# A change to a kernel

A Trainium2 kernel in Tile. Each change is traced through the code before it is run; then its result is given, and at the end why.

## The inputs

From the reference program:

~~~python
D_MODEL = 1024
BATCH = 1
SEQ = 256
DEPTH = 2
DIFF_QK_DIM = 64
DIFF_V_DIM = 2 * DIFF_QK_DIM
N_DIFF_HEADS = (D_MODEL // 2) // DIFF_V_DIM
DIFF_WIDTH = N_DIFF_HEADS * DIFF_V_DIM
SG_GROUP_DIM = 128
N_SG_GROUPS = (D_MODEL // 2) // SG_GROUP_DIM
SG_WIDTH = N_SG_GROUPS * SG_GROUP_DIM
MIX_WIDTH = DIFF_WIDTH + SG_WIDTH
CHUNK = 128
QK_COLS = N_DIFF_HEADS * 2 * DIFF_QK_DIM
IN_COLS = 2 * QK_COLS + DIFF_WIDTH + 2 * SG_WIDTH
ROPE_THETA = 10000.0
Q_BLOCK = 128
N_EXPERT_GROUPS = 4
EXPERTS_PER_GROUP = 8
N_EXPERTS = N_EXPERT_GROUPS * EXPERTS_PER_GROUP
TOP_K_IN_GROUP = 2
D_EXPERT = 512
DEEPNORM_ALPHA = (2.0 * DEPTH) ** 0.25
DEEPNORM_BETA = (8.0 * DEPTH) ** -0.25
LN_EPS = 1e-5
ADA_SCALE = 0.1
kernel_name = "hymba_diffattn_sgmlp_hmoe_deepnorm"
~~~

The reference program's inputs, by name, type and shape:

~~~text
x: float32 [1, 256, 1024]
c: float32 [1, 1024]
w_ada: float32 [2, 1024, 6144]
b_ada: float32 [2, 6144]
w_in: float32 [2, 1024, 2560]
lambda_q1: float32 [2, 64]
lambda_k1: float32 [2, 64]
lambda_q2: float32 [2, 64]
lambda_k2: float32 [2, 64]
subln_g: float32 [2, 128]
sg_ln_g: float32 [2, 4, 128]
sg_ln_b: float32 [2, 4, 128]
w_spatial: float32 [2, 4, 128, 128]
b_spatial: float32 [2, 4, 128]
w_out: float32 [2, 1024, 1024]
ln1_g: float32 [2, 1024]
ln1_b: float32 [2, 1024]
w_group: float32 [2, 1024, 4]
b_group: float32 [2, 4]
w_router: float32 [2, 4, 1024, 8]
b_router: float32 [2, 4, 8]
w_gate: float32 [2, 32, 1024, 512]
w_up: float32 [2, 32, 1024, 512]
w_down: float32 [2, 32, 512, 1024]
ln2_g: float32 [2, 1024]
ln2_b: float32 [2, 1024]
~~~

## The kernel

This version passes the check below. Parts that the changes do not touch are left out, as marked.

~~~python
import math
from contextlib import ExitStack
import concourse.bass as bass
import concourse.tile as tile
from concourse import mybir
from concourse._compat import with_exitstack
F32 = mybir.dt.float32
BF16 = mybir.dt.bfloat16
I32 = mybir.dt.int32
AF = mybir.ActivationFunctionType
ALU = mybir.AluOpType
AX = mybir.AxisListType
PSUM = bass.MemoryType.PSUM
P = 128
SLOTS = 64
RING = 16
EPS = 1e-5
LNEXP = "natural_log_exp_and_others"
# ... lines 19 to 27 left out
):
    nc = tc.nc
    V, S, G, T = nc.vector, nc.scalar, nc.gpsimd, nc.tensor
    L = w_in.shape[0]
    D = x.shape[2]
    NT = x.shape[1]
    NTC = NT // P
    KD = D // P
    DE = w_gate.shape[3]
    KF = DE // P
    NE = w_gate.shape[1]
    NG = w_group.shape[2]
    EG = NE // NG
    NQ = NE // 4
    H = 4
# ... lines 43 to 45 left out
    ring = ctx.enter_context(tc.tile_pool(name="ring", bufs=RING))
    const = ctx.enter_context(tc.tile_pool(name="const", bufs=1))
    small = ctx.enter_context(tc.tile_pool(name="small", bufs=2))
    rows = ctx.enter_context(tc.tile_pool(name="rows", bufs=2))
    pa = ctx.enter_context(tc.tile_pool(name="pa", bufs=2, space=PSUM))
    py = ctx.enter_context(tc.tile_pool(name="py", bufs=2, space=PSUM))
    pm = ctx.enter_context(tc.tile_pool(name="pm", bufs=2, space=PSUM))
    stream = []
    def add(key, src):
        stream.append((key, src))
    def add_k(keys_srcs):
        for hf in range(2):
            for key, w in keys_srcs:
                add(key + (hf,), w.rearrange("(p k) f -> p k f", k=KD)[:, 4 * hf:4 * hf + 4, :])
    def add_ada(l, qs):
        add_k([(("ada", l, q), w_ada[l][:, q * 512:(q + 1) * 512]) for q in qs])
    def add_in(l, secs):
        for s in secs:
            add_k([(("in", l, s), w_in[l][:, s * 512:(s + 1) * 512])])
    def add_out(l):
        for hf in (1, 0):
            for h in range(2):
                add(("out", l, h, hf), w_out[l][hf * 512:(hf + 1) * 512, h * 512:(h + 1) * 512]
                    .rearrange("(k p) f -> p k f", p=P))
    def add_experts(l):
        for e in range(0, NE, 2):
            for nm, w in (("gate", w_gate), ("up", w_up)):
                add_k([((nm, l, e + j), w[l, e + j]) for j in (0, 1)])
            for h in range(2):
                for j in (0, 1):
                    add(("down", l, e + j, h), w_down[l, e + j][:, h * 512:(h + 1) * 512]
                        .rearrange("(k p) f -> p k f", p=P))
    Q_, K_, V_, U_, VS_ = 0, 1, 2, 3, 4
    for l in range(L):
        if l == 0:
            for q in range(4):
                add_ada(0, [q])
            add_in(l, [Q_])
# ... lines 84 to 96 stand in the diff
    pos = {"issued": 0, "done": 0}
    def pump(limit=RING):
        while pos["issued"] < len(stream) and pos["issued"] - pos["done"] < limit:
            key, src = stream[pos["issued"]]
            t = ring.tile([P, 4 * 512], F32, tag="w", name="w_" + "_".join(map(str, key)))
            v = t.rearrange("p (k f) -> p k f", k=4)
            nc.sync.dma_start(v, src)
            held[key] = v
            pos["issued"] += 1
    def done(*keys):
        done_keys.update(keys)
        while pos["done"] < len(stream) and stream[pos["done"]][0] in done_keys:
            held.pop(stream[pos["done"]][0])
            pos["done"] += 1
        pump()
    cT = const.tile([P, KD], F32, name="cT")
# ... lines 113 to 120 stand in the diff
    badac = const.tile([P, L, 6, KD], F32, name="badac")
    nc.sync.dma_start(badac, b_ada.rearrange("l (s p k) -> p l s k", s=6, k=KD))
    cos = const.tile([P, NTC, 32], F32, name="cos")
# ... lines 124 to 129 stand in the diff
    G.affine_select(ident, ident, pattern=[[-1, P]], base=0, channel_multiplier=1,
                    compare_op=ALU.not_equal, fill=1.0)
    identb = const.tile([P, P], BF16, name="identb")
    V.tensor_copy(identb, ident)
    maskb = const.tile([P, P], BF16, name="maskb")
    G.memset(maskb, 0.0)
    G.affine_select(maskb, maskb, pattern=[[-1, P]], base=0, channel_multiplier=1,
                    compare_op=ALU.is_ge, fill=-3.0e37)
    onesb = const.tile([P, P], BF16, name="onesb")
    G.memset(onesb, 1.0)
    upper = const.tile([P, P], BF16, name="upper")
    G.memset(upper, 1.0)
    G.affine_select(upper, upper, pattern=[[1, P]], base=0, channel_multiplier=-1,
                    compare_op=ALU.is_gt, fill=0.0)
    ones = const.tile([1, P], F32, name="ones")
    G.memset(ones, 1.0)
    iota = const.tile([P, SLOTS], F32, name="iota")
    G.iota(iota, pattern=[[1, SLOTS]], base=-int(OFF), channel_multiplier=0,
           allow_small_or_imprecise_dtypes=True)
    desc = const.tile([P, 8], F32, name="desc")
# ... lines 150 to 156 stand in the diff
    rw = const.tile([NROW, D], F32, name="rw")
    rws = const.tile([NROW, 1], F32, name="rws")
    G.memset(rws, ALPHA)
    for r in (R_LN2G + L - 1, R_LN2B + L - 1):
        G.affine_select(rws, rws, pattern=[[0, 1]], base=-r, channel_multiplier=1,
                        compare_op=ALU.not_equal, fill=1.0)
    G.affine_select(rws, rws, pattern=[[0, 1]], base=R_ADA - 1, channel_multiplier=-1,
                    compare_op=ALU.is_ge, fill=1.0)
    sublnc = const.tile([P, L], F32, name="sublnc")
    brt = const.tile([NG + NE, L], F32, name="brt")
    selg = const.tile([P, 2], F32, name="selg")
    for i in range(2):
        V.tensor_tensor(selg[:, i:i + 1], ident[:, 64 * i:64 * i + 1], ident[:, 64 * i + 32:64 * i + 33], op=ALU.add)
    wrs = [const.tile([P, KD, NG + NE], F32, name=f"wr{l}") for l in range(L)]
# ... lines 171 to 173 left out
    def lam_init(l):
        return 0.8 - 0.6 * math.exp(-0.3 * l)
    def setup_loads(fp):
        dma(rw[R_LN1G:R_LN1G + L], ln1_g)
        dma(rw[R_LN1B:R_LN1B + L], ln1_b)
        dma(rw[R_LN2G:R_LN2G + L], ln2_g)
        dma(rw[R_LN2B:R_LN2B + L], ln2_b)
        for l in range(L):
            dma(rw[R_ADA + 2 * l:R_ADA + 2 * l + 2], b_ada[l].rearrange("(s d) -> s d", s=6)[2::3])
        dma(rw[R_SG:R_SG + L, 0:512], sg_ln_g.rearrange("l g f -> l (g f)"))
        dma(rw[R_SG:R_SG + L, 512:1024], sg_ln_b.rearrange("l g f -> l (g f)"))
        dma(rw[R_BS:R_BS + 1], b_spatial.rearrange("(o l) g t -> o (l g t)", o=1))
        dma(sublnc, subln_g.rearrange("l (p o) -> p l o", o=1))
        dma(brt[0:NG], b_group.rearrange("l (g o) -> g l o", o=1))
        dma(brt[NG:NG + NE], b_router.rearrange("l g (e o) -> (g e) l o", o=1))
        for i, w in enumerate((ln1_g, ln1_b, ln2_g, ln2_b)):
            dma(lncol[:, i], w.rearrange("l (p k) -> p l k", k=KD))
        for l in range(L):
            wsp = fp.tile([P, 4, P], F32, tag="e", name=f"wsp{l}")
            dma(wsp, w_spatial[l].rearrange("g t s -> t g s"))
            G.affine_select(wsp, wsp, pattern=[[0, 4], [-1, P]], base=0, channel_multiplier=1,
                            compare_op=ALU.is_ge, fill=0.0)
            stage["w", l] = wsp
        lst = fp.tile([1, 2, 512], F32, tag="zv", name="lamst")
        lamv = lst[:, 0, :].rearrange("o (l v f) -> o l v f", l=L, v=4)
        for i, w in enumerate((lambda_q1, lambda_k1, lambda_q2, lambda_k2)):
            dma(lamv[:, :, i, :], w.rearrange("(o l) f -> o l f", o=1))
        stage["lam"] = lst
        for l in range(L):
            st = fp.tile([P, 3 * P], F32, tag="aT", name=f"rst{l}")
            rg = st[:, 0:KD * NG].rearrange("p (k g) -> p k g", g=NG)
            dma(rg, w_group[l].rearrange("(p k) g -> p k g", k=KD))
            G.tensor_copy(wrs[l][:, :, 0:NG], rg)
            rr = st[:, P:P + KD * NE].rearrange("p (g k e) -> p g k e", g=NG, e=EG)
            dma(rr, w_router[l].rearrange("g (p k) e -> p g k e", k=KD))
            G.tensor_copy(wrs[l][:, :, NG:].rearrange("p k (g e) -> p g k e", g=NG), rr)
# ... lines 210 to 222 left out
        V.tensor_reduce(sm, pr, axis=AX.X, op=ALU.add)
# ... lines 224 to 229 left out
        ps = pm.tile([P, 512], F32, tag="m", name="lamps")
        T.matmul(ps[:, 0:L], ones, lr, start=True, stop=True)
        V.tensor_copy(lam, ps[:, 0:L])
    def spread(ps, r, c0, start, stop):
        T.matmul(ps, ident[0:NROW, r:r + 1].to_broadcast([NROW, P]), rw[:, c0:c0 + 512],
                 start=start, stop=stop)
# ... lines 236 to 244 left out
    def ada_cols(l, first, base, pool):
        ps = pa.tile([P, 512], F32, tag="a", name=f"ada{l}_{base}")
        for k in range(KD):
            for j in range(4):
                T.matmul(ps[32 * j:32 * j + 32], csw[:, k, :], held["ada", l, base + j, k // 4][:, k % 4, :],
                         start=(k == 0), stop=(k == KD - 1))
            if k % 4 == 3:
                done(*[("ada", l, base + j, k // 4) for j in range(4)])
        r = pool.tile([P, 512], F32, tag="t2", name=f"adar{l}_{first}")
        S.copy(r, ps)
        raw = small.tile([P, 2, KD], F32, tag="adaraw", name=f"adaraw{l}_{first}")
        for k0 in (0, 4):
            tp = pm.tile([64, 4, 2, 2, 32], F32, tag="m", name="adaT")
            for k in range(4):
                T.transpose(tp[:, k].rearrange("p w h c -> p (w h c)"), r[:, k0 + k::KD], ident)
            for h in range(2):
                V.tensor_copy(raw[64 * h:64 * h + 64, :, k0:k0 + 4].rearrange("p w k -> p k w"),
                              tp[:, :, :, h, 0])
        ada_add(l, first, raw)
# ... lines 264 to 273 left out
            r = pool.tile([P, 512], F32, tag="t2", name=f"adar{l}_{first}_{q}")
# ... lines 275 to 282 left out
    def gate_row(l, base, which, pool):
        ps = pa.tile([P, 512], F32, tag="a", name=f"gate{l}_{base}")
        row = ident[0:NROW, R_ADA + 2 * l + which // 3:R_ADA + 2 * l + which // 3 + 1].to_broadcast([NROW, 32])
        for i in range(2):
            T.matmul(ps[64 * i:64 * i + 32], row, rw[:, i * 512:(i + 1) * 512], start=True, stop=False)
        for k in range(0, KD, 2):
            for i in range(2):
                w = held["ada", l, base + i, k // 4]
                for j in range(2):
                    p0 = 64 * i + 32 * j
                    T.matmul(ps[p0:p0 + 32], csw[:, k + j, :], w[:, (k + j) % 4, :],
                             start=(k == 0 and j == 1), stop=(k == KD - 2))
            if k % 4 == 2:
                done(*[("ada", l, base + i, k // 4) for i in range(2)])
        r = pool.tile([P, 512], F32, tag="t2", name=f"gr{l}_{which}")
        S.copy(r, ps)
        full = rows.tile([P, D], F32, tag="row", name=f"gt{l}_{which}")
        for h in range(2):
            ps2 = pm.tile([P, 512], F32, tag="m", name="gtps")
            T.matmul(ps2, selg[:, h:h + 1].to_broadcast([P, P]), r, start=True, stop=True)
            V.tensor_scalar_add(full[:, h * 512:(h + 1) * 512], ps2, 1.0)
        return full
    def rescale_step(h, r, op):
        ps = pm.tile([P, 512], F32, tag="m", name="rsps")
        spread(ps, r, h * 512, True, True)
        for tci in range(NTC):
# ... lines 309 to 313 left out
    def affine_cols(l, sub):
        gc = small.tile([P, KD], F32, tag=f"gc{sub}", name=f"gc{l}_{sub}")
        bc = small.tile([P, KD], F32, tag=f"bc{sub}", name=f"bc{l}_{sub}")
        sh, sc = modc[:, l, 2 * sub, :], modc[:, l, 2 * sub + 1, :]
        V.tensor_scalar_add(gc, sc, 1.0)
        if sub == 0 and l == 0:
            V.tensor_copy(bc, sh)
            return gc, bc
        g, b = (lncol[:, 0, l], lncol[:, 1, l]) if sub else (lncol[:, 2, l - 1], lncol[:, 3, l - 1])
        V.tensor_tensor(bc, b, gc, op=ALU.mult)
        V.tensor_tensor(bc, bc, sh, op=ALU.add)
        V.tensor_tensor(gc, gc, g, op=ALU.mult)
        return gc, bc
    def rstd_of(dst, v, scale, shape, nm):
        ve = small.tile(shape, F32, tag="rs_v" + nm, name="rsv")
        V.tensor_scalar(ve, v, scale, EPS, op0=ALU.mult, op1=ALU.add)
        y = small.tile(shape, F32, tag="rs_y" + nm, name="rsy")
# ... lines 331 to 353 stand in the diff
            for k in range(4):
                T.transpose(ps[:, k, :], X[:, tci, kk + k, :], ident)
# ... lines 356 to 362 stand in the diff
    def section(l, s, tci):
        ps = pa.tile([P, 512], F32, tag="a", name=f"sec{l}_{s}_{tci}")
        for k in range(KD):
            T.matmul(ps, hT[:, k, tci * P:(tci + 1) * P], held["in", l, s, k // 4][:, k % 4, :],
                     start=(k == 0), stop=(k == KD - 1))
# ... lines 368 to 386 stand in the diff
        def rope(ps, which, tci):
            pv = ps.rearrange("t (m h f) -> t m h f", h=2, f=32)
            a = fp.tile([P, 8, 2, 32], F32, tag="t2", name="ropea")
            b = fp.tile([P, 8, 2, 32], F32, tag="t2", name="ropeb")
            cb = cos[:, tci, :].unsqueeze(1).to_broadcast([P, 16, 32])
            sb = sin[:, tci, :].unsqueeze(1).to_broadcast([P, 8, 32])
            V.tensor_tensor(a.rearrange("t m h f -> t (m h) f"), ps.rearrange("t (m f) -> t m f", f=32), cb,
                            op=ALU.mult)
            V.tensor_tensor(b[:, :, 0, :], pv[:, :, 1, :], sb, op=ALU.mult)
            V.tensor_tensor(b[:, :, 1, :], pv[:, :, 0, :], sb, op=ALU.mult)
            V.tensor_tensor(a[:, :, 0, :], a[:, :, 0, :], b[:, :, 0, :], op=ALU.subtract)
            V.tensor_tensor(a[:, :, 1, :], a[:, :, 1, :], b[:, :, 1, :], op=ALU.add)
            rq[which, tci] = a.rearrange("t m h f -> t (m h f)")
        def qk_T(which, tci):
            a = rq.pop((which, tci))
            ps = pm.tile([P, H, P], F32, tag="m", name="qkTps")
            for h in range(H):
                T.transpose(ps[:, h, :], a[:, h * P:(h + 1) * P], ident)
            S.copy(qk[:, which, :, tci * P:(tci + 1) * P], ps)
        zv = fp.tile([P, NTC, 512], F32, tag="zv", name="zv")
        def vs_part(tci):
# ... lines 408 to 424 stand in the diff
                for tci in range(NTC):
                    V.tensor_tensor(zv[:, tci, :], zv[:, tci, :], ps, op=op)
        kcols = [(0, P), (P, 3 * P)]
        es = {}
        def scores(h):
            s_ps = py.tile([P, 2, 512], F32, tag="s", name=f"s{h}")
            for qc in range(2):
                c0, c1 = kcols[qc]
                for m in range(2):
                    T.matmul(s_ps[:, m, c0:c1], qk[64 * m:64 * m + 64, 0, h, qc * P:(qc + 1) * P],
                             qk[64 * m:64 * m + 64, 1, h, 0:(qc + 1) * P], start=True, stop=True)
                for m in range(2):
                    T.matmul(s_ps[:, m, c1 - P:c1], identb, maskb, start=False, stop=True,
                             skip_group_check=True)
            mx = small.tile([P, 2, 2], F32, tag="mx", name="mx")
            e = fp.tile([P, 2, 3 * P], F32, tag="e", name=f"e{h}")
            sm = small.tile([P, 2, 2], F32, tag="smx", name="smx")
            for qc in range(2):
                c0, c1 = kcols[qc]
                V.tensor_reduce(mx[:, qc, :], s_ps[:, :, c0:c1], axis=AX.X, op=ALU.max)
            V.tensor_scalar_mul(mx, mx, -0.125)
            for qc in range(2):
                c0, c1 = kcols[qc]
                for m in range(2):
                    S.activation(e[:, m, c0:c1], s_ps[:, m, c0:c1], AF.Exp, scale=0.125,
                                 bias=mx[:, qc, m:m + 1], accum_out=sm[:, qc, m:m + 1])
            V.reciprocal(sm, sm)
            V.tensor_scalar_mul(sm[:, :, 1], sm[:, :, 1], lam[:, l:l + 1])
            for qc in range(2):
                c0, c1 = kcols[qc]
                V.tensor_scalar_mul(e[:, 0, c0:c1], e[:, 0, c0:c1], sm[:, qc, 0:1])
                V.scalar_tensor_tensor(e[:, 0, c0:c1], e[:, 1, c0:c1], sm[:, qc, 1:2], e[:, 0, c0:c1],
                                       op0=ALU.mult, op1=ALU.add)
            es[h] = e
        aTs = {}
        def a_T(h):
            e = es.pop(h)
            ps = pm.tile([P, 3, P], F32, tag="m", name="aTps")
            for i in range(3):
                T.transpose(ps[:, i, :], e[:, 0, i * P:(i + 1) * P], ident)
            t = fp.tile([P, 3, P], F32, tag="aT", name=f"aT{h}")
            V.tensor_copy(t, ps)
            aTs[h] = t
        cat = [None]
        def att(qc, vv):
            o_ps = pa.tile([P, 512], F32, tag="a", name=f"att{qc}")
            ov = o_ps.rearrange("t (h d) -> t h d", h=H)
            for h in range(H):
                vh = slice(h * P, (h + 1) * P)
                if qc == 0:
                    T.matmul(ov[:, h, :], aTs[h][:, 0, :], vv[:, 0, vh], start=True, stop=True)
                else:
                    T.matmul(ov[:, h, :], aTs[h][:, 1, :], vv[:, 0, vh], start=True, stop=False)
                    T.matmul(ov[:, h, :], aTs[h][:, 2, :], vv[:, 1, vh], start=False, stop=True)
            return ov
        def att_norm(ov, qc):
            ss = small.tile([P, H], F32, tag="attss", name="attss")
            at = fp.tile([P, H, P], F32, tag="t2", name=f"at{qc}")
            for h in range(H):
                S.activation(at[:, h, :], ov[:, h, :], AF.Square, accum_out=ss[:, h:h + 1])
            rs = small.tile([P, H], F32, tag="attrs", name="attrs")
            rstd_of(rs, ss, 1.0 / P, [P, H], "at")
            V.tensor_tensor(at, ov, rs.unsqueeze(2).to_broadcast([P, H, P]), op=ALU.mult)
            return at
        def att_T(qc, at):
            ps = pm.tile([P, H, P], F32, tag="m", name="attT")
            for h in range(H):
                T.transpose(ps[:, h, :], at[:, h, :], ident)
            V.tensor_scalar(cat[0][:, 0:H, qc * P:(qc + 1) * P], ps, sublnc[:, l:l + 1], 1.0 - lam_init(l),
                            op0=ALU.mult, op1=ALU.mult)
        def spatial():
            ps = py.tile([P, 2, 512], F32, tag="s", name="mix")
            cat[0] = fp.tile([P, KD, NT], F32, tag="qk", name="cat")
            for n in range(NTC):
                spread(ps[:, n, :], R_BS, l * 512, True, True)
                for g in range(4):
                    T.matmul(ps[:, n, g * P:(g + 1) * P], zv[:, n, g * P:(g + 1) * P], wT[:, g, :],
                             start=False, stop=True, skip_group_check=True)
                V.tensor_tensor(cat[0][:, 4:8, n * P:(n + 1) * P], zu[:, :, n * P:(n + 1) * P],
                                ps[:, n, :].rearrange("c (g t) -> c g t", g=4), op=ALU.mult)
        zu = fp.tile([P, 4, NT], F32, tag="zu", name="zu")
        def u_part(g):
            ps = pa.tile([P, 512], F32, tag="a", name=f"u{g}")
            for k in range(KD):
                T.matmul(ps[:, 0:NT], held["in", l, U_, k // 4][:, k % 4, g * P:(g + 1) * P], hT[:, k, :],
                         start=(k == 0), stop=(k == KD - 1))
                if g == 3 and k % 4 == 3:
                    done(("in", l, U_, k // 4))
            S.activation(zu[:, g, :], ps[:, 0:NT], AF.Gelu)
        q1 = section(l, Q_, 1)
# ... lines 515 to 517 left out
        if l == 0:
            setup_compute()
            gt1 = gate_row(l, 4, 2, fp)
        k0 = section(l, K_, 0)
        qk_T(0, 1)
        rope(k0, 1, 0)
        k1 = section(l, K_, 1)
        qk_T(1, 0)
        rope(k1, 1, 1)
# ... lines 527 to 557 stand in the diff
            w = held["out", l, h, hf]
            for kk in range(4):
                T.matmul(o_ps[tci][:, h, :], cat[0][:, 4 * hf + kk, tci * P:(tci + 1) * P], w[:, kk, :],
                         start=(hf == 1 and kk == 0), stop=(hf == 0 and kk == 3))
            if tci == NTC - 1:
                done(("out", l, h, hf))
        for tci in range(NTC):
            for h in range(2):
                wo(tci, h, 1)
            at = att_norm(ovs[tci], tci)
            att_T(tci, at)
        for tci in range(NTC):
            for h in range(2):
# ... lines 571 to 579 stand in the diff
        xv = Xn(tci, h)
        V.tensor_tensor(xv, xv, t.rearrange("t (p k) -> t p k", k=KD), op=ALU.add)
    def one_hot_max(lg, n, nm):
        shape = [P, NTC, n]
        m = small.tile([P, NTC, 1], F32, tag="ohm" + nm, name="ohm" + nm)
        V.tensor_reduce(m, lg, axis=AX.X, op=ALU.max)
        oh = small.tile(shape, F32, tag="oh" + nm, name="oh" + nm)
        V.tensor_tensor(oh, lg, m.to_broadcast(shape), op=ALU.is_equal)
        V.tensor_tensor(oh, oh, desc[:, 0:n].unsqueeze(1).to_broadcast(shape), op=ALU.mult)
        f = small.tile([P, NTC, 1], F32, tag="ohf" + nm, name="ohf" + nm)
        V.tensor_reduce(f, oh, axis=AX.X, op=ALU.max)
# ... lines 591 to 596 stand in the diff
        NL = NG + NE
        ps = pa.tile([P, 512], F32, tag="a", name="rt")
        for k in range(KD):
            T.matmul(ps[0:NL, 0:NT], wr[:, k, :], hT[:, k, :], start=(k == 0), stop=(k == KD - 1))
        lgT = fp.tile([NL, NT], F32, tag="zu", name="lgT")
        V.tensor_scalar_add(lgT, ps[0:NL, 0:NT], brt[:, l:l + 1])
        ps2 = pa.tile([P, 512], F32, tag="a", name="rt2")
        for tci in range(NTC):
# ... lines 605 to 610 stand in the diff
        V.tensor_tensor(ge, gl, gm.to_broadcast([P, NTC, NG]), op=ALU.subtract)
        S.activation(ge, ge, AF.Exp)
        gp = small.tile([P, NTC, 1], F32, tag="gp", name="gp")
        V.tensor_reduce(gp, ge, axis=AX.X, op=ALU.add)
        V.reciprocal(gp, gp)
        sh4 = [P, NTC, NG, EG]
        big = small.tile(sh4, F32, tag="big", name="big", bufs=1)
        for tci in range(NTC):
            V.tensor_tensor(big[:, tci], lg[:, tci, NG:].rearrange("p (g e) -> p g e", g=NG),
                            goh[:, tci, :].unsqueeze(2).to_broadcast([P, NG, EG]), op=ALU.mult)
        sel = small.tile([P, NTC, EG], F32, tag="sel", name="sel")
        V.tensor_reduce(sel, big.rearrange("p c g e -> p c e g"), axis=AX.X, op=ALU.add)
# ... lines 623 to 626 left out
        V.tensor_tensor(d, m2, m1, op=ALU.subtract)
# ... lines 628 to 631 left out
        V.tensor_tensor(w1, w1, gp, op=ALU.mult)
        w2 = small.tile([P, NTC, 1], F32, tag="w2", name="w2")
        V.tensor_tensor(w2, w1, d, op=ALU.mult)
        both = small.tile([P, NTC, EG], F32, tag="both", name="both")
        V.tensor_tensor(both, o1, o2, op=ALU.add)
        V.tensor_tensor(o1, o1, w1.to_broadcast([P, NTC, EG]), op=ALU.mult)
        V.tensor_tensor(o2, o2, w2.to_broadcast([P, NTC, EG]), op=ALU.mult)
        V.tensor_tensor(o1, o1, o2, op=ALU.add)
        comb = small.tile(sh4, F32, tag="comb", name="comb")
        mk = small.tile(sh4, BF16, tag="mk", name="mk")
        for tci in range(NTC):
# ... lines 643 to 648 left out
        T.matmul(pos_ps[:, 0, :], upper, mkf[:, 0, :], start=True, stop=True)
        T.matmul(pos_ps[:, 1, :], upper, mkf[:, 1, :], start=True, stop=False)
        T.matmul(pos_ps[:, 1, :], onesb, mkf[:, 0, :], start=False, stop=True)
        cnt_ps = ps3[:, 128:128 + NE]
        T.matmul(cnt_ps, onesb, mkf[:, 0, :], start=True, stop=False)
        T.matmul(cnt_ps, onesb, mkf[:, 1, :], start=False, stop=True)
        posm = small.tile([P, NTC, NE], F32, tag="posm", name="posm")
        V.scalar_tensor_tensor(posm, mkf, -OFF, pos_ps, op0=ALU.mult, op1=ALU.add)
        ovc = small.tile([P, NTC, NE], F32, tag="ovc", name="ovc")
        V.tensor_scalar(ovc, pos_ps, float(SLOTS), None, op0=ALU.is_ge)
        V.tensor_tensor(ovc, ovc, comb.rearrange("p c g e -> p c (g e)"), op=ALU.mult)
        cm = small.tile([P, 1], F32, tag="cm", name="cm")
# ... lines 661 to 668 stand in the diff
            for tci in range(NTC):
                sh = [P, 4, SLOTS]
                V.tensor_tensor(g[:, tci, :].rearrange("p (e s) -> p e s", s=SLOTS), iota.unsqueeze(1).to_broadcast(sh),
                                posm[:, tci, 4 * q:4 * q + 4].unsqueeze(2).to_broadcast(sh), op=ALU.is_equal)
            Gs[q] = g
        def weights(q):
            w = mp.tile([P, NTC, 4 * SLOTS], F32, tag="W", name=f"W{q}")
            for tci in range(NTC):
                sh = [P, 4, SLOTS]
                V.tensor_tensor(w[:, tci, :].rearrange("p (e s) -> p e s", s=SLOTS),
                                Gs[q][:, tci, :].rearrange("p (e s) -> p e s", s=SLOTS),
                                comb[:, tci, 4 * q:4 * q + 4].unsqueeze(2).to_broadcast(sh), op=ALU.mult)
            Ws[q] = w
        def gather(q):
            g = Gs[q]
            for j in range(2):
                XTs[2 * q + j] = mp.tile([P, KD, P], F32, tag="XT", name=f"XT{2 * q + j}", bufs=3)
            for kk in range(0, KD, 2):
# ... lines 687 to 691 left out
                for k in (kk, kk + 1):
                    for j in range(2):
# ... lines 694 to 697 left out
                        else:
                            S.activation(dst, ps[:, k - kk, j, :], AF.Identity,
                                         scale=gc[:, k:k + 1], bias=bc[:, k:k + 1])
        y = [py.tile([P, 2, 512], F32, tag="s", name=f"y{tci}") for tci in range(NTC)]
        wts, eos = {}, {}
        def proj(i, nm):
            xt = XTs[i]
            ps = pa.tile([P, 512], F32, tag="a", name=f"{nm}{i}")
            for k in range(KD):
                for j in range(2):
                    T.matmul(ps[64 * j:64 * j + 64], xt[:, k, 64 * j:64 * j + 64],
                             held[nm, l, 2 * i + j, k // 4][:, k % 4, :], start=(k == 0), stop=(k == KD - 1))
                if k % 4 == 3:
                    done(*[(nm, l, 2 * i + j, k // 4) for j in range(2)])
            return ps
        def scatter(i):
            wt, eo = wts.pop(i), eos.pop(i)
            for tci in range(NTC):
# ... lines 716 to 721 stand in the diff
            for tci in range(NTC):
                T.transpose(ps[:, tci, :], w[:, tci, (i % 2) * P:(i % 2 + 1) * P], ident)
            t = mp.tile([P, NTC, P], F32, tag="wt", name=f"wt{i}", bufs=1)
            S.copy(t, ps)
# ... lines 726 to 729 left out
        for i in range(NE // 2):
            gps = proj(i, "gate")
            sg = mp.tile([P, 512], F32, tag="sg", name=f"sg{i}", bufs=1)
            S.activation(sg, gps, AF.Silu)
# ... lines 734 to 746 left out
            ps = pm.tile([P, KF, P], F32, tag="m", name="atps")
            for kk in range(KF):
                T.transpose(ps[:, kk, :], a[:, kk * P:(kk + 1) * P], ident)
            aT = mp.tile([P, KF, P], F32, tag="aT", name=f"eaT{i}", bufs=1)
            V.tensor_copy(aT, ps)
            eo = mp.tile([P, 2, 512], F32, tag="eo", name=f"eo{i}", bufs=1)
            for h in range(2):
                ps = pm.tile([P, 512], F32, tag="m", name="dps")
                for kk in range(KF):
                    for j in range(2):
# ... lines 757 to 788 stand in the diff
                        for k in range(KD):
                            T.matmul(ps[:, 0:NT], w[:, k, :], hT[:, k, :], start=(k == 0), stop=(k == KD - 1))
                    aT = mp.tile([P, NT], F32, tag="sg", name="ova", bufs=1)
                    S.activation(aT, gps[:, 0:NT], AF.Silu)
                    V.tensor_tensor(aT, aT, ups[:, 0:NT], op=ALU.mult)
                    for tci in range(NTC):
                        for h in range(2):
                            T.matmul(y[tci][:, h, :], aT[:, tci * P:(tci + 1) * P], wd[:, h * 512:(h + 1) * 512],
                                     start=(kk == 0), stop=(kk == KF - 1))
                for tci in range(NTC):
                    for h in range(2):
                        t = mp.tile([P, 512], F32, tag="t2", name="ovt")
                        V.tensor_scalar_mul(t, y[tci][:, h, :], ovc[:, tci, bass.ds(e, 1)])
# ... lines 802 to 812 stand in the diff
            if l == 0:
                for tci in range(NTC):
# ... lines 815 to 850 stand in the diff
_OUTS = [((1, 256, 1024), 'float32')]
def _rope_tables(seq, dim):
    import numpy as _np
    inv = 1.0 / (_np.float32(10000.0) ** (_np.arange(0, dim, 2, dtype=_np.float32) / _np.float32(dim)))
    ang = _np.arange(seq, dtype=_np.float32)[:, None] * inv[None, :].astype(_np.float32)
    return _np.cos(ang).astype(_np.float32), _np.sin(ang).astype(_np.float32)
def kernel(**inputs):
# ... lines 858 to 864 left out
    def take(name, a):
        arrays[f"in_{name}_dram"] = a
        args.append(nc.dram_tensor(f"in_{name}_dram", a.shape, _mybir.dt.from_np(a.dtype),
# ... lines 868 to 873 left out
    for i, (shape, dtype) in enumerate(_OUTS):
        args.append(nc.dram_tensor(f"out_{i}_dram", shape, _mybir.dt.from_np(_np.dtype(dtype)),
# ... lines 876 to 880 left out
~~~

## The check

Each version is built for the chip and then run in the instruction-level simulator with its race detector on. The run must end, and the outputs must be finite and agree with the reference within bounds. A version can fail by a data race, a semaphore race, a deadlock, NaN or inf, wrong values, a read of memory that it has not written, or a refusal by the build. The simulator fills memory that was never written with NaN and refuses most reads of bytes that still belong to an earlier tile. Tile gives a tile its slot at its first write; tiles of one tag take their slots in the order in which the code first writes them, while other ready work may be reordered; a deadlock over slots is found when the kernel is built.

## Change 1, to the kernel above

~~~diff
--- before.py
+++ after.py
@@ -84,13 +84,12 @@
         add_ada(l, [4, 5])
         if l > 0:
             add_in(l, [Q_])
-        add_in(l, [K_, VS_, U_])
-        add_ada(l, [6, 7, 8, 9])
-        add_in(l, [V_])
-        add_out(l)
-        add_ada(l, [10, 11])
+        add_in(l, [K_, VS_, U_, V_])
         if l + 1 < L:
             add_ada(l + 1, [0, 1, 2, 3])
+        add_out(l)
+        add_ada(l, [6, 7, 8, 9])
+        add_ada(l, [10, 11])
         add_experts(l)
     held = {}
     done_keys = set()
@@ -113,8 +112,6 @@
     nc.sync.dma_start(cT, c.rearrange("o (p k) -> (o p) k", k=KD))
     X = const.tile([P, NTC, KD, P], F32, name="X")
     hT = const.tile([P, KD, NT], F32, name="hT")
-    for tci in range(NTC):
-        nc.sync.dma_start(hT.rearrange("p k t -> p (k t)")[:, tci * D:(tci + 1) * D], x[0, tci * P:(tci + 1) * P, :])
     def Xn(tci, half=None):
         v = X[:, tci] if half is None else X[:, tci, :, half * 64:(half + 1) * 64]
         return v.rearrange("t k p -> t p k")
@@ -124,6 +121,9 @@
     nc.sync.dma_start(cos, rope_cos.rearrange("(c p) f -> p c f", p=P))
     sin = const.tile([P, NTC, 32], F32, name="sin")
     nc.sync.dma_start(sin, rope_sin.rearrange("(c p) f -> p c f", p=P))
+    pump(6)
+    for tci in range(NTC):
+        nc.sync.dma_start(hT.rearrange("p k t -> p (k t)")[:, tci * D:(tci + 1) * D], x[0, tci * P:(tci + 1) * P, :])
     pump()
     ident = const.tile([P, P], F32, name="ident")
     G.memset(ident, 0.0)
@@ -150,7 +150,7 @@
     G.iota(desc, pattern=[[-1, 8]], base=8, channel_multiplier=0, allow_small_or_imprecise_dtypes=True)
     epsc = const.tile([P, 1], F32, name="epsc")
     G.memset(epsc, EPS)
-    dma = S.dma_start
+    dma = G.dma_start
     lncol = const.tile([P, 4, L, KD], F32, name="lncol")
     assert L == 2
     R_LN1G, R_LN1B, R_LN2G, R_LN2B, R_ADA, R_SG, R_BS, NROW = 0, 2, 4, 6, 8, 12, 14, 15
@@ -331,23 +331,36 @@
         S.activation(y, ve, AF.Ln)
         S.activation(y, y, AF.Exp, scale=-0.5)
         t = small.tile(shape, F32, tag="rs_t" + nm, name="rst")
-        V.tensor_tensor(t, y, y, op=ALU.mult)
-        V.tensor_tensor(t, t, ve, op=ALU.mult)
+        if shape[1] == 1:
+            V.scalar_tensor_tensor(t, y, ve, y, op0=ALU.mult, op1=ALU.mult)
+        else:
+            V.tensor_tensor(t, y, y, op=ALU.mult)
+            V.tensor_tensor(t, t, ve, op=ALU.mult)
         V.tensor_scalar(t, t, -0.5, 1.5, op0=ALU.mult, op1=ALU.add)
         V.tensor_tensor(dst, y, t, op=ALU.mult)
-    def layer_stats(tci):
+    def mean_rstd(st):
+        mv = small.tile([P, 2], F32, tag="mv", name="mv")
+        V.bn_aggr(mv, st)
+        rs = small.tile([P, 1], F32, tag="rs", name="rs")
+        rstd_of(rs, mv[:, 1:2], 1.0, [P, 1], "ln")
+        return mv[:, 0:1], rs
+    def normalise(tci):
         st = small.tile([P, 2, 6], F32, tag="bnst", name="bnst")
         flat = X[:, tci].rearrange("t k p -> t (k p)")
         for h in range(2):
             V.bn_stats(st[:, h, :], flat[:, h * 512:(h + 1) * 512])
-        mv = small.tile([P, 2], F32, tag="mv", name="mv")
-        V.bn_aggr(mv, st)
-        rs = small.tile([P, 1], F32, tag="rs", name="rs")
-        rstd_of(rs, mv[:, 1:2], 1.0, [P, 1], "ln")
-        return mv, rs, flat
-    def normalise(tci):
-        mv, rs, flat = layer_stats(tci)
-        V.tensor_scalar(flat, flat, mv[:, 0:1], rs, op0=ALU.subtract, op1=ALU.mult)
+        mu, rs = mean_rstd(st)
+        V.tensor_scalar(flat, flat, mu, rs, op0=ALU.subtract, op1=ALU.mult)
+    def normalise_psum(tci, ps):
+        st = small.tile([P, 2, 6], F32, tag="bnst", name="bnst")
+        for h in range(2):
+            V.bn_stats(st[:, h, :], ps[:, h, :])
+        mu, rs = mean_rstd(st)
+        nm = small.tile([P, 1], F32, tag="nm", name="nm")
+        V.scalar_tensor_tensor(nm, mu, -1.0, rs, op0=ALU.mult, op1=ALU.mult)
+        S.activation(Xn(tci, 1), ps[:, 1, :].rearrange("t (p k) -> t p k", k=KD), AF.Identity, scale=rs, bias=nm)
+        V.tensor_scalar(Xn(tci, 0), ps[:, 0, :].rearrange("t (p k) -> t p k", k=KD), mu, rs,
+                        op0=ALU.subtract, op1=ALU.mult)
     def make_hT(gc, bc, tci):
         for kk in range(0, KD, 4):
             ps = pm.tile([P, 4, P], F32, tag="m", name="hTps")
@@ -356,7 +369,7 @@
             for i in range(4):
                 k = kk + i
                 dst = hT[:, k, tci * P:(tci + 1) * P]
-                if i < 3:
+                if i % 2 == 0:
                     V.tensor_scalar(dst, ps[:, i, :], gc[:, k:k + 1], bc[:, k:k + 1], op0=ALU.mult, op1=ALU.add)
                 else:
                     S.activation(dst, ps[:, i, :], AF.Identity, scale=gc[:, k:k + 1], bias=bc[:, k:k + 1])
@@ -368,19 +381,20 @@
             if tci == NTC - 1 and k % 4 == 3:
                 done(("in", l, s, k // 4))
         return ps
-    def mixing(l, fp):
+    def mixing(l, fp, y_prev):
         gc, bc = affine_cols(l, 0)
         if l > 0:
             gt1 = gate_row(l, 4, 2, fp)
         for tci in range(NTC):
             if l > 0:
-                normalise(tci)
+                normalise_psum(tci, y_prev[tci])
             make_hT(gc, bc, tci)
             if tci == 0:
                 q0 = section(l, Q_, 0)
         if l == 0:
             for tci in range(NTC):
                 G.tensor_scalar_mul(X[:, tci], X[:, tci], ALPHA)
+            setup_loads(fp)
         qk = fp.tile([P, 2, H, NT], F32, tag="qk", name="qk")
         wT = wTs[l]
         rq = {}
@@ -408,17 +422,19 @@
             ps = section(l, VS_, tci)
             S.activation(zv[:, tci, :], ps, AF.Gelu)
         def vs_norm():
+            mv = small.tile([P, NTC, 4, 2], F32, tag="sgmv", name="sgmv")
             for tci in range(NTC):
-                mv = small.tile([P, 4, 2], F32, tag="sgmv", name="sgmv")
                 for g in range(4):
                     st = small.tile([P, 6], F32, tag="sgst", name="sgst")
                     V.bn_stats(st, zv[:, tci, g * P:(g + 1) * P])
-                    V.bn_aggr(mv[:, g, :], st)
-                rs = small.tile([P, 4], F32, tag="sgrs", name="sgrs")
-                rstd_of(rs, mv[:, :, 1], 1.0, [P, 4], "sg")
+                    V.bn_aggr(mv[:, tci, g, :], st)
+            rs = small.tile([P, NTC, 4], F32, tag="sgrs", name="sgrs")
+            rstd_of(rs.rearrange("p c g -> p (c g)"), mv[:, :, :, 1].rearrange("p c g -> p (c g)"), 1.0,
+                    [P, NTC * 4], "sg")
+            for tci in range(NTC):
                 for g in range(4):
                     z = zv[:, tci, g * P:(g + 1) * P]
-                    V.tensor_scalar(z, z, mv[:, g, 0:1], rs[:, g:g + 1], op0=ALU.subtract, op1=ALU.mult)
+                    V.tensor_scalar(z, z, mv[:, tci, g, 0:1], rs[:, tci, g:g + 1], op0=ALU.subtract, op1=ALU.mult)
             for c0, op in ((0, ALU.mult), (512, ALU.add)):
                 ps = pm.tile([P, 512], F32, tag="m", name="sgps")
                 spread(ps, R_SG + l, c0, True, True)
@@ -527,31 +543,33 @@
         vs_part(0)
         qk_T(1, 1)
         vs_part(1)
+        S.preload_act_table_set(LNEXP)
         u_part(0)
+        vs_norm()
         u_part(1)
         u_part(2)
         u_part(3)
         S.preload_act_table_set(LNEXP)
         scores(0)
-        vs_norm()
-        ada_cols(l, 2, 6, fp)
         scores(1)
+        vv = fp.tile([P, NTC, 512], F32, tag="vv", name="vv")
+        S.copy(vv[:, 0, :], section(l, V_, 0))
         a_T(0)
+        scores(2)
         if l > 0:
             rescale_step(0, R_LN2G + l - 1, ALU.mult)
             rescale_step(0, R_LN2B + l - 1, ALU.add)
-        scores(2)
         a_T(1)
+        scores(3)
+        S.copy(vv[:, 1, :], section(l, V_, 1))
+        if l + 1 < L:
+            ada_cols(l + 1, 0, 0, fp)
+        a_T(2)
         if l > 0:
             rescale_step(1, R_LN2G + l - 1, ALU.mult)
             rescale_step(1, R_LN2B + l - 1, ALU.add)
-        scores(3)
+        a_T(3)
         spatial()
-        vv = fp.tile([P, NTC, 512], F32, tag="zv", name="vv")
-        a_T(2)
-        S.copy(vv[:, 0, :], section(l, V_, 0))
-        a_T(3)
-        S.copy(vv[:, 1, :], section(l, V_, 1))
         ovs = [att(qc, vv) for qc in range(2)]
         o_ps = [py.tile([P, 2, 512], F32, tag="s", name=f"wo{tci}") for tci in range(NTC)]
         def wo(tci, h, hf):
@@ -571,9 +589,6 @@
                 wo(tci, h, 0)
                 residual(tci, h, o_ps[tci][:, h, :], gt1, fp)
             normalise(tci)
-        gt_holder.append(gate_row(l, 10, 5, fp))
-        if l + 1 < L:
-            ada_cols(l + 1, 0, 0, fp)
     def residual(tci, h, ps, gt, pool):
         t = pool.tile([P, 512], F32, tag="t2", name="res")
         V.tensor_tensor(t, ps, gt[:, h * 512:(h + 1) * 512], op=ALU.mult)
@@ -591,6 +606,7 @@
         V.tensor_tensor(oh, oh, f.to_broadcast(shape), op=ALU.is_equal)
         return m, oh
     def routing(l, wr, fp):
+        ada_cols(l, 2, 6, fp)
         gc, bc = affine_cols(l, 1)
         for tci in range(NTC):
             make_hT(gc, bc, tci)
@@ -605,6 +621,7 @@
             T.transpose(ps2[:, tci * NL:(tci + 1) * NL], lgT[:, tci * P:(tci + 1) * P], ident[0:NL, 0:NL])
         lg = small.tile([P, NTC, NL], F32, tag="lg", name="lg", bufs=1)
         V.tensor_copy(lg.rearrange("p c n -> p (c n)"), ps2[:, 0:NTC * NL])
+        gt2 = gate_row(l, 10, 5, fp)
         gl = lg[:, :, 0:NG]
         gm, goh = one_hot_max(gl, NG, "g")
         ge = small.tile([P, NTC, NG], F32, tag="ge", name="ge")
@@ -661,8 +678,8 @@
         V.tensor_reduce(cm, cnt_ps, axis=AX.X, op=ALU.max)
         ci = small.tile([P, 1], I32, tag="ci", name="ci")
         V.tensor_copy(ci, cm)
-        return gc, bc, comb.rearrange("p c g e -> p c (g e)"), posm, ovc, ci
-    def experts(l, gc, bc, comb, posm, ovc, ci, mp):
+        return gc, bc, comb.rearrange("p c g e -> p c (g e)"), posm, ovc, ci, gt2
+    def experts(l, gc, bc, comb, posm, gt2, mp):
         Gs, Ws, XTs = {}, {}, {}
         def selection(q):
             g = mp.tile([P, NTC, 4 * SLOTS], F32, tag="G", name=f"G{q}")
@@ -716,6 +733,10 @@
                 for h in range(2):
                     T.matmul(y[tci][:, h, :], wt[:, tci, :], eo[:, h, :],
                              start=(i == 0), stop=(i == NE // 2 - 1))
+        def add_x():
+            for tci in range(NTC):
+                for h in range(2):
+                    T.matmul(y[tci][:, h, :], ident, Xn(tci, h), start=False, stop=False)
         def w_T(i):
             w = Ws[i // 2]
             ps = pm.tile([P, NTC, P], F32, tag="m", name="wtps")
@@ -757,32 +778,43 @@
                         T.matmul(ps[64 * j:64 * j + 64], aT[:, kk, 64 * j:64 * j + 64],
                                  held["down", l, 2 * i + j, h][:, kk, :],
                                  start=(kk == 0), stop=(kk == KF - 1))
-                if h == 0:
-                    V.tensor_copy(eo[:, h, :], ps)
-                else:
-                    S.copy(eo[:, h, :], ps)
+                V.tensor_tensor(eo[:, h, :], ps, gt2[:, h * 512:(h + 1) * 512], op=ALU.mult)
                 done(*[("down", l, 2 * i + j, h) for j in range(2)])
             eos[i] = eo
             if i == NE // 2 - 3:
                 rescale(R_LN1G + l, R_LN1B + l)
+                if l + 1 == L:
+                    for nm, r in (("g", R_LN2G), ("b", R_LN2B)):
+                        if nm == "g":
+                            fin[nm] = rows.tile([P, D], F32, tag="row", name="fing")
+                        else:
+                            fin[nm] = mp.tile([P, D], F32, tag="fin", name="finb", bufs=1)
+                        for h in range(2):
+                            ps = pm.tile([P, 512], F32, tag="m", name="finps")
+                            spread(ps, r + l, h * 512, True, True)
+                            S.copy(fin[nm][:, h * 512:(h + 1) * 512], ps)
+            if i == NE // 2 - 2:
+                add_x()
         S.preload_act_table_set(LNEXP)
         scatter(NE // 2 - 1)
         return y
-    def spill(l, ovc, ci, gt, mp):
+    def spill(l, ovc, ci, gt, y, mp):
         n = nc.values_load(ci[0:1, 0:1], min_val=0, max_val=NT)
         with tc.If(n > SLOTS):
+            for tci in range(NTC):
+                for h in range(2):
+                    V.tensor_copy(Xn(tci, h), y[tci][:, h, :].rearrange("t (p k) -> t p k", k=KD))
             with tc.For_i(0, NE, 1) as e:
-                y = [py.tile([P, 2, 512], F32, tag="s", name=f"ov{tci}") for tci in range(NTC)]
                 for kk in range(KF):
                     f0 = kk * P
                     wg = mp.tile([P, KD, P], F32, tag="XT", name="ovg", bufs=3)
-                    nc.sync.dma_start(wg, w_gate[l][bass.ds(e, 1), :, f0:f0 + P].rearrange(
+                    G.dma_start(wg, w_gate[l][bass.ds(e, 1), :, f0:f0 + P].rearrange(
                         "o (p k) f -> p (o k) f", k=KD))
                     wu = mp.tile([P, KD, P], F32, tag="XT", name="ovu", bufs=3)
-                    nc.sync.dma_start(wu, w_up[l][bass.ds(e, 1), :, f0:f0 + P].rearrange(
+                    G.dma_start(wu, w_up[l][bass.ds(e, 1), :, f0:f0 + P].rearrange(
                         "o (p k) f -> p (o k) f", k=KD))
                     wd = mp.tile([P, D], F32, tag="eo", name="ovd", bufs=1)
-                    nc.sync.dma_start(wd, w_down[l][bass.ds(e, 1), f0:f0 + P, :].rearrange("o p f -> p (o f)"))
+                    G.dma_start(wd, w_down[l][bass.ds(e, 1), f0:f0 + P, :].rearrange("o p f -> p (o f)"))
                     gps = pa.tile([P, 512], F32, tag="a", name="ovgp")
                     ups = pa.tile([P, 512], F32, tag="a", name="ovup")
                     for ps, w in ((gps, wg), (ups, wu)):
@@ -802,11 +834,15 @@
                         V.tensor_tensor(t, t, gt[:, h * 512:(h + 1) * 512], op=ALU.mult)
                         xv = Xn(tci, h)
                         V.tensor_tensor(xv, xv, t.rearrange("t (p k) -> t p k", k=KD), op=ALU.add)
-    gt_holder = []
+            for tci in range(NTC):
+                for h in range(2):
+                    T.matmul(y[tci][:, h, :], ident, Xn(tci, h), start=True, stop=True)
+    y = None
+    fin = {}
     for l in range(L):
         with tc.tile_pool(name=f"front{l}", bufs=2) as fp0:
             class FP:
-                bufs = {"t2": 3, "qk": 1, "zv": 1, "e": 2, "aT": 4, "zu": 1}
+                bufs = {"t2": 3, "qk": 1, "zv": 1, "e": 2, "aT": 2, "zu": 1, "vv": 1}
                 def tile(self, shape, dt, tag, name, bufs=None):
                     return fp0.tile(shape, dt, tag=tag, name=name + f"_{l}", bufs=bufs or self.bufs[tag])
             fp = FP()
@@ -815,36 +851,29 @@
                     xn = hT.rearrange("p k t -> p (k t)")[:, tci * D:(tci + 1) * D]
                     (V.tensor_copy if tci else S.copy)(X[:, tci], xn.rearrange("t (p k) -> t k p", k=KD))
                 ada_cols_first(0, 0, 0, fp)
-                setup_loads(fp)
-            mixing(l, fp)
-            gc, bc, comb, posm, ovc, ci = routing(l, wrs[l], fp)
+            mixing(l, fp, y)
+            gc, bc, comb, posm, ovc, ci, gt2 = routing(l, wrs[l], fp)
         with tc.tile_pool(name=f"moe{l}", bufs=2) as mp0:
             class MP:
                 bufs = {"t2": 1, "G": 1, "W": 1}
                 def tile(self, shape, dt, tag, name, bufs=None):
                     return mp0.tile(shape, dt, tag=tag, name=name + f"_{l}", bufs=bufs or self.bufs[tag])
             mp = MP()
-            y = experts(l, gc, bc, comb, posm, ovc, ci, mp)
-            gt2 = gt_holder.pop()
-            for tci in range(NTC):
-                for h in range(2):
-                    residual(tci, h, y[tci][:, h, :], gt2, mp)
-            spill(l, ovc, ci, gt2, mp)
+            y = experts(l, gc, bc, comb, posm, gt2, mp)
+            spill(l, ovc, ci, gt2, y, mp)
+            S.preload_act_table_set(LNEXP)
             if l + 1 == L:
-                fin = {}
-                for nm, r in (("g", R_LN2G), ("b", R_LN2B)):
-                    fin[nm] = rows.tile([P, D], F32, tag="row", name="fin" + nm)
+                for tci in range(NTC):
+                    st = small.tile([P, 2, 6], F32, tag="bnst", name="bnst")
                     for h in range(2):
-                        ps = pm.tile([P, 512], F32, tag="m", name="finps")
-                        spread(ps, r + l, h * 512, True, True)
-                        S.copy(fin[nm][:, h * 512:(h + 1) * 512], ps)
-                for tci in range(NTC):
-                    normalise(tci)
-                    o = mp.tile([P, D], F32, tag="XT", name="o", bufs=3)
-                    V.tensor_tensor(o.rearrange("t (p k) -> t p k", k=KD), Xn(tci),
-                                    fin["g"].rearrange("t (p k) -> t p k", k=KD), op=ALU.mult)
-                    V.tensor_tensor(o, o, fin["b"], op=ALU.add)
-                    S.dma_start(out[0, tci * P:(tci + 1) * P, :], o)
+                        V.bn_stats(st[:, h, :], y[tci][:, h, :])
+                    mu, rs = mean_rstd(st)
+                    for h in range(2):
+                        o = mp.tile([P, 512], F32, tag=("sg", "a")[h], name=f"o{tci}{h}", bufs=1)
+                        c0 = slice(h * 512, (h + 1) * 512)
+                        V.scalar_tensor_tensor(o, y[tci][:, h, :], mu, fin["g"][:, c0], op0=ALU.subtract, op1=ALU.mult)
+                        V.scalar_tensor_tensor(o, o, rs, fin["b"][:, c0], op0=ALU.mult, op1=ALU.add)
+                        (nc.sync if h else S).dma_start(out[0, tci * P:(tci + 1) * P, c0], o)
 _INS = ['x', 'c', 'w_ada', 'b_ada', 'w_in', 'lambda_q1', 'lambda_k1', 'lambda_q2', 'lambda_k2', 'subln_g',
         'sg_ln_g', 'sg_ln_b', 'w_spatial', 'b_spatial', 'w_out', 'ln1_g', 'ln1_b', 'w_group', 'b_group',
         'w_router', 'b_router', 'w_gate', 'w_up', 'w_down', 'ln2_g', 'ln2_b']
~~~

### Trace

1. The diff, hunk by hunk.
   - Stream: `add_in(l, [K_, VS_, U_, V_])`, then next-layer `ada` 0-3, `out`, `ada` 6-9, 10-11, experts.
   - Start: the x loads into `hT` move after `pump(6)`; `dma` becomes `G.dma_start`.
   - `rstd_of`: fused path when `shape[1] == 1`. New `mean_rstd` and `normalise_psum` (PSUM tag "s" into `X`). `make_hT` changes its engine split.
   - `mixing` takes `y_prev`; `setup_loads` moves inside it. `vs_norm` batches both chunks in `mv [P,2,4,2]`.
   - The attention order changes; `vv` gets its own tag; `ada_cols` and `gate_row` move.
   - Experts: `eo` times `gt2`, `add_x`, fin rows, tag "fin". `spill` reuses `y`. The output is formed from `y`.
   - FP: "aT" 4 to 2, "vv" 1.

2. Ring order. Does every `held[...]` lookup find an issued key? Layer 0 consumes ada 0-3, Q, ada 4-5, K, VS, U, V, ada(1,0-3), out, ada 6-9, ada 10-11, experts. K, VS, U and V are two entries each, retired in stream order. After `section(l, V_, 1)` the prefix is done, so the 16-entry window starts at the eight `("ada",1,0..3,hf)` entries; next come four `out` entries, hf 1 before hf 0, as `wo` reads them. In `routing`, `ada_cols(l, 2, 6, fp)` finds 6-9 and `gate_row(l, 10, 5, fp)` finds 10-11. Layer 1 adds no later ada, and `if l + 1 < L` guards the use too. Orders agree.

3. Moved setup. Who reads `rw`, `lncol`, `sublnc` or `brt` before `setup_loads`? `affine_cols(0, 0)` returns `gc, bc` after reading only `modc`. `setup_compute()` and `gate_row(l, 4, 2, fp)` follow `setup_loads(fp)` in code. `ada_cols_first` already preceded the loads, so that order is not new. Staging uses two "e" tiles (2 slots), one "zv", and two `rst` tiles on "aT" (2 slots). The `rst` readers are the `G.tensor_copy` calls beside them, so those slots free. None of these DMAs transposes, so the GpSimd queue is legal.

4. x loads. `pump(6)` fills six empty ring slots, and then x goes to `hT`. The copies into `X` come later, and `make_hT` overwrites `hT` only after them by tracked dependence.

5. `rstd_of`: `(y*ve)*y` equals the former `y*y*ve`; `ve` is `[P,1]`, legal as a pointer scalar. In `vs_norm`, `mv[:, :, :, 1]` has steps 8 and 2 with four groups, so "(c g)" merges at step 2 over 8 entries. `[P, NTC*4]` takes the else branch. Every `mv` entry is written before the read.

6. "aT" has 2 slots but four tiles `aT0..aT3`. Does that deadlock? All `a_T` calls precede `att` in code, and `aT0` is read by both `att(0)` and `att(1)`. The copy into `aT2` therefore waits for the `aT0` readers. Those are `ov[:, 0, :]` of both tiles, needing `aT0`, `vv` and two "a" banks; none needs `aT2`. `vv` is now apart from `zv` and both halves are written before `a_T(2)` in code. In layer 0 the "a" tiles before `att0` are V1 and the ada tile, both copied out by ScalarE.

7. Can PE reach these readers? `aTps2` and `aTps3` may hold both "m" slots while their copies wait, but `att` uses no "m". In layer 1 the `rescale_step` tiles use the slot beside `aTps2` before `aTps3`. Other ready work may be reordered, so heads 0 and 1 of `att0` and `att1` can be placed first; each bank keeps its own head order. `att1` takes the second "a" slot after `att0`. Then `aT0` and `aT1` free, `aT2` and `aT3` are written, and heads 2 and 3 follow. A strictly in-order schedule would hang, but the stated scheduling rule permits the escape. This remains the largest doubt.

8. "e" has two slots: `scores(2)` needs e0 freed by `a_T(0)`, and `scores(3)` needs e1 freed by `a_T(1)`; both come earlier. `cat` on "qk" waits for the last `scores` reads, which do not depend on `cat`.

9. Accumulation in `y`. `scatter` starts the group with `start=(i == 0)` and `add_x` runs at i = 14 with `start=False`. Per the Trainium skill's PSUM page, a matmul without the first flag adds where the bit is set, and scatter 0 set all 512 columns. The final scatter has i = 15. Each h is its own bank, so no other start clears it. X was rescaled at i = 13, so `y` = scaled X plus the gated experts. `gt2` is the same on every partition, since `selg` is broadcast, so gating `eo` by row slots is equal to gating after the scatter.

10. Is the moving operand `Xn(tci, h)` legal? It is `[128, 64, 8]`, 512 elements from SBUF, step 128 for k and 1 for p, partitions through dim 0. Stationary `ident` is F32 as well. The output is one 2 KiB bank. The 3-D against 2-D shape is not contradicted by a printed check.

11. `normalise_psum`: reads tag "s" tiles that live past the moe pool, since `py` is outside. Layer 1's `s0` must wait for these reads, which depend only on `y`. `nm = -mu*rs`, so ScalarE and VectorE compute the same map, on banks 1 and 0. Each vector operation has one PSUM tensor. Both halves of X are written before `make_hT`.

12. `spill`: the taken branch copies `y` to X, loops over `y` with fresh starts, adds to X, then writes X back with `start=True`. If not taken, `y` stands. Either way the next reader has the sum, and no second pair of "s" tiles is requested.

13. Output: `(y-mu)*g`, then `*rs + b`, is layer norm. `rows` holds gt2 and fing in two slots; layer 1's gt1 is finished after `residual`. `finb` has its own tag. The "sg" and "a" tiles are read by DMA before reuse through tracking.

14. Space: front gains 4096 bytes for `vv` and loses 2 x 1536 for "aT", a net 1024; moe gains 4096 for "fin". The constants and small tiles are partly left out, so a total cannot be formed.

15. Weighing. No value or ordering fault appears. The riskiest change is two "aT" slots for four heads; it is closed by the separate `vv` tag and the readiness of heads 0 and 1 in both `att` tiles. Next come unseen space and the 3-D matmul operand. The forecast is a pass.

Verdict before the run: it passes the check (chance of passing: 68 in 100).

### Result

The version deadlocked.

~~~text
DeadlockException: Deadlock detected!
Tile aT2_0_860 (needed by I-861, InstTensorCopy from kernel.py::482) is waiting for a slot of tag 'aT' of pool 'front0' (bufs=2); all of that tag's slots are held by aT0_0_717, aT1_0_748.
Tile w_gate_0_0_0_934 (needed by I-935, InstDMACopy from kernel.py::102) is waiting for a slot of tag 'w' of pool 'ring' (bufs=16); all of that tag's slots are held by w_ada_0_10_0_830, w_ada_0_10_1_834, w_ada_0_11_0_832, w_ada_0_11_1_836, w_ada_0_6_0_642, w_ada_0_6_1_806, w_ada_0_7_0_648, w_ada_0_7_1_808, w_ada_0_8_0_780, w_ada_0_8_1_810, w_ada_0_9_0_786, w_ada_0_9_1_812, w_out_0_0_0_545, w_out_0_0_1_503, w_out_0_1_0_551, w_out_0_1_1_509.
If the tiles on a line above must be live at the same time, raise bufs= for their tag or give some of them another tag.
  line 906, in kernel: with _tile.TileContext(nc) as tc:
~~~

## Trying a fix

Step 7 named this hang before dismissing it: `aT2` waits in `front0` (`bufs=2`) while `aT0` and `aT1` hold both slots until the later `att` calls. The blocked `w_gate` follows from the held `out` and `ada` entries. A repair must put heads 0 and 1 of both chunks before `a_T(2)`.

~~~diff
--- before.py
+++ after.py
@@ -483,8 +483,6 @@
             aTs[h] = t
         cat = [None]
-        def att(qc, vv):
-            o_ps = pa.tile([P, 512], F32, tag="a", name=f"att{qc}")
-            ov = o_ps.rearrange("t (h d) -> t h d", h=H)
-            for h in range(H):
+        def att(ov, qc, vv, hs):
+            for h in hs:
                 vh = slice(h * P, (h + 1) * P)
                 if qc == 0:
@@ -565,4 +563,8 @@
         if l + 1 < L:
             ada_cols(l + 1, 0, 0, fp)
+        ovs = [pa.tile([P, 512], F32, tag="a", name=f"att{qc}").rearrange("t (h d) -> t h d", h=H)
+               for qc in range(2)]
+        for qc in range(2):
+            att(ovs[qc], qc, vv, (0, 1))
         a_T(2)
         if l > 0:
@@ -571,5 +573,6 @@
         a_T(3)
         spatial()
-        ovs = [att(qc, vv) for qc in range(2)]
+        for qc in range(2):
+            att(ovs[qc], qc, vv, (2, 3))
         o_ps = [py.tile([P, 2, 512], F32, tag="s", name=f"wo{tci}") for tci in range(NTC)]
         def wo(tci, h, hf):
~~~

All readers of `aT0` and `aT1` now precede `aT2` and `aT3`, so two slots suffice and no SBUF is added. The attention tiles hold both "a" slots longer, but `a_T`, `rescale_step` and `spatial` use only "m" and "s". Each bank keeps its head order, so accumulation is unchanged. What remains is a fault that the deadlock hid, in the rewritten `y` path or `spill`. Chance of passing: 73 in 100.

The patched version passed the check.

The run confirms that two "aT" slots suffice once heads 0 and 1 of both chunks are consumed early; it was not run on a chip. The patch cures the fault and keeps the change, holding both "a" banks through `spatial()`. "A repair must put heads 0 and 1 of both chunks before `a_T(2)`" is too strong: four slots would also break the wait, but they need 3072 bytes more per partition, which would first have to be freed elsewhere.

## Why change 1 failed

The case is decided by code order: a slot is free for a tag's next tile only after the last reader of the tile that held it. Tile gives slots at first writes, in the order in which the code writes them, and this kernel runs under `tc.manual_schedule()`, so each engine issues its instructions in the order written and no later reader is brought forward on its engine. Before the change `"aT": 4` gave each head its own slot, so the order of `att` did not matter.

On a chip. The build stops while the instructions are being ordered, so no program exists and nothing reaches a chip.

The trace in hindsight. Steps 6 and 7 found the right tag, the right tiles and the reader order, even noting that "A strictly in-order schedule would hang". Step 7 then closed it with "the stated scheduling rule permits the escape", and step 15 leaned on "the readiness of heads 0 and 1 in both `att` tiles". The rule says that ready work *may* be reordered, but the kernel enters `tc.manual_schedule()` in the lines left out, and under it each engine issues its instructions in the order written, so the scheduler cannot bring `att(1)` head 0 ahead of `att(0)` head 2. A permission that does not hold within an engine here was relied on. The patched version writes that order into the code, and it passed with the same two slots.

Step 2's key order holds, but matching keys did not show that ring slots would be freed. Step 14's net 1024 bytes is right, and the patched version passed with that allocation. No second fault showed.

To carry over. When a change lowers `bufs` for a tag, or moves the writes or reads of its tiles, take each tile of the tag and count in code order that tile and the later ones of the tag written before its last reader. If the count exceeds the slots for any of them, under `tc.manual_schedule()` do not rely on reordering of ready work to free one: move the readers ahead in the code, or keep the slots.
